# Two-layer trunk of feed-forward, state-space and gated linear-attention blocks

A Trainium2 kernel in Tile, and a series of changes to it. Each change is traced through the code, then its result is given.

`PLAN` runs six phases over 512 tokens of 1024 channels: four `ffn` phases, with `mix0` and `mix1` between them. `WeightStream` loads weight blocks into three raw slots and splits each into an F32R high and low part in seven-slot tags, and the activations are split the same way, so that `prod` and `rows` build each product from three matmuls that accumulate in PSUM. `tail` ends each phase by normalizing the accumulators, adding them to `x` and, where a phase follows, transposing its input into `hi` and `lo`, with two of the four token chunks left to that phase through `late`. `mix1` drives two generators, `work` for the projections and `steps` for the two head pairs, whose `levels` combine masked block products at doubling block sizes. Semaphores are generated from the tile accesses, and a tile takes its tag's slot at its first write once the earlier holder is released.

## The inputs

The reference program's inputs, by name, type and shape:

~~~text
x: float32 [1, 512, 1024]
norm_g: float32 [2, 6, 1024]
ffn_wg: float32 [2, 2, 1024, 2816]
ffn_wu: float32 [2, 2, 1024, 2816]
ffn_wd: float32 [2, 2, 2816, 1024]
even_w_in: float32 [1, 1024, 1536]
even_w_out: float32 [1, 1024, 1024]
s5_lam_re: float32 [1, 32, 64]
s5_lam_im: float32 [1, 32, 64]
s5_log_dt: float32 [1, 32]
s5_b_re: float32 [1, 32, 64, 16]
s5_b_im: float32 [1, 32, 64, 16]
s5_c_re: float32 [1, 32, 16, 64]
s5_c_im: float32 [1, 32, 16, 64]
s5_d: float32 [1, 512]
s5_w_glu: float32 [1, 512, 512]
sgu_norm_g: float32 [1, 512]
sgu_w: float32 [1, 4, 128, 128]
sgu_b: float32 [1, 4, 128]
odd_w_in: float32 [1, 1024, 2560]
odd_w_out: float32 [1, 1024, 1024]
pool_w: float32 [1, 4, 128, 128]
pool_scale: float32 [1, 512]
hgrn_lb: float32 [2, 512]
hgrn_onorm_g: float32 [1, 128]
~~~

## The kernel

This version passes the check below. Parts that the changes do not touch are left out, as marked.

~~~python
from contextlib import ExitStack
import numpy as np
import concourse.bass as bass
import concourse.tile as tile
from concourse import mybir
from concourse.masks import make_identity
F32 = mybir.dt.float32
F32R = mybir.dt.float32r
BF16 = mybir.dt.bfloat16
I32 = mybir.dt.int32
U8 = mybir.dt.uint8
AF = mybir.ActivationFunctionType
ALU = mybir.AluOpType
PSUM = bass.MemoryType.PSUM
P = 128
D = 1024
S = 512
NT = S // P
KC = D // P
DFF = 2816
NF = DFF // P
EPS = 1e-6
MAGIC = 1597463007 - 2147483648
NW = 7
NRAW = 3
LAST = 4
NG = 11
SIDE = 6
PLAN = [("ffn", 0, 0), ("mix0", 0), ("ffn", 0, 1), ("ffn", 1, 0), ("mix1", 1), ("ffn", 1, 1)]
def bcast_rows(ap, n=P):
    return bass.AP(ap.tensor, ap.offset, [[0, n]] + list(ap.ap))
class WeightStream:
    def __init__(self, nc, raw_pool, w_pool, blocks):
        self.nc, self.raw_pool, self.w_pool, self.blocks = nc, raw_pool, w_pool, blocks
        self.loaded = 0
        self.ready = 0
        self.raw = {}
        self.hi = {}
        self.lo = {}
    def load_to(self, n):
        while self.loaded < min(n, len(self.blocks)):
            i = self.loaded
            t = self.raw_pool.tile([P, 1024], F32, tag="raw", name=f"raw{i}")
            self.nc.sync.dma_start(t, self.blocks[i])
            self.raw[i] = t
            self.loaded += 1
    def prep_to(self, n):
        nc = self.nc
        while self.ready < min(n, len(self.blocks)):
# ... lines 50 to 52 left out
            hi = self.w_pool.tile([P, 1024], F32R, tag="whi", name=f"whi{i}")
            lo = self.w_pool.tile([P, 1024], F32R, tag="wlo", name=f"wlo{i}")
# ... lines 55 to 59 left out
    def get(self, i, ahead=None):
        self.prep_to(i + 1 if ahead is None else ahead)
        return self.hi[i], self.lo[i]
    def drop(self, i):
        self.hi.pop(i)
        self.lo.pop(i)
EXPC = (0.5000000014281457, 0.16666666722192697, 0.041666456872305246, 0.008333297080112975,
        0.0013934534247318222, 0.0001990043051848724)
SINC = (-0.1666666663000182, 0.008333331258194613, -0.00019840886053771096, 2.7526219478615407e-06,
        -2.3902349233051487e-08)
COSC = (-0.4999999999781816, 0.041666666497395304, -0.0013888884489787151, 2.4801059982473756e-05,
        -2.7525272027716247e-07, 1.99143991118511e-09)
TWO_PI = (6.28125, 0.001934051513671875, 1.255665914356996e-06)
ROUND = 12582912.0
def vexp(nc, dst, src, n, i):
    V = nc.vector
# ... lines 76 to 86 left out
class S5Tables:
    def __init__(self, trunk, pool):
        self.tr, self.pool, self.nc = trunk, pool, trunk.nc
        self.mats = trunk.tc.dram_tile([4, P, 2560], F32, name="s5_mats")
        self.phase = trunk.tc.dram_tile([4, P, 1024], F32, name="s5_phase")
        self.decay = trunk.cp.tile([P, 16], F32, tag="s5_decay", name="s5_decay")
    def build(self):
        nc, pool, tr = self.nc, self.pool, self.tr
        V, G = nc.vector, nc.gpsimd
        def buf(tag, nm):
            return pool.tile([P, 512], F32, tag=tag, name=f"s5_{nm}", bufs=5)
        sc = pool.tile([P, 11 * S], F32, tag="gb", name="s5_scratch")
# ... lines 99 to 102 left out
        nc.gpsimd.dma_start(bc, src[:, 64:576])
        cc = buf("gl", "cc")
        nc.gpsimd.dma_start(cc, src[:, 576:1088])
        yield
        lr, li, ldt, dsk = (par[:, 16 * k:16 * k + 16] for k in range(4))
        wk = buf("gh", "wk")
        def w32(k):
            return wk[:, 32 * k:32 * k + 32]
        def w16(k):
            return wk[:, 16 * k:16 * k + 16]
# ... lines 113 to 185 left out
        bb = buf("gh", "bb")
        t1b = buf("gl", "t1")
        t2b = buf("gl", "t2")
        def v16(ap):
            return ap.rearrange("p (j c) -> p j c", c=16)
        def bcl(ap):
            return ap.unsqueeze(2).to_broadcast([P, 16, 16])
# ... lines 193 to 205 left out
        cnr, cni = v16(cn[:, 0:256]), v16(cn[:, 256:512])
        rz = buf("gh", "rr"), buf("gl", "ri")
        zr, zi = sc[:, 0:512], sc[:, 512:1024]
        car, cai = sc[:, 1024:1664], sc[:, 1664:2304]
# ... lines 210 to 220 left out
            def fac(w):
                return w[:, j0:j0 + 4].unsqueeze(3).to_broadcast([P, 4, n, 16])
            def vec(w):
                return w[:, j0:j0 + 4].unsqueeze(2).to_broadcast([P, 4, n, 16])
# ... lines 225 to 230 left out
        for grp in range(4):
# ... lines 232 to 235 left out
            for q, z in enumerate((zr, zi)):
                for j in range(4):
                    nc.tensor.transpose(pm[:, q, P * j:P * j + P], z[:, P * j:P * j + P], tr.ident)
            for q, z in enumerate((zr, zi)):
                G.tensor_copy(rz[q].rearrange("p (j b n) -> p j b n", j=4, b=4),
# ... lines 241 to 257 left out
            for j in range(4):
                V.scalar_tensor_tensor(tv[:, j], tr.ident, dsk[:, j0 + j:j0 + j + 1], tv[:, j], ALU.mult, ALU.add)
            yield
            G.memset(e3r[:, :, 0], 1.0)
# ... lines 262 to 289 left out
class Trunk:
    def __init__(self, ctx, tc, a, out):
# ... lines 292 to 295 left out
        self.cp = ent(tc.tile_pool(name="cp", bufs=1))
        self.raw_pool = ent(tc.tile_pool(name="rawp", bufs=NRAW))
        self.w_pool = ent(tc.tile_pool(name="wp", bufs=NW))
        self.gp = ent(tc.tile_pool(name="gp", bufs=1))
        self.tp = ent(tc.tile_pool(name="tp", bufs=2))
        self.sp = ent(tc.tile_pool(name="sp", bufs=4))
        self.ps = ent(tc.tile_pool(name="ps", bufs=4, space=PSUM))
        blocks = []
        self.first = {}
        for ph in PLAN:
            self.first[ph] = len(blocks)
            blocks += self.phase_blocks(ph)
        self.ws = WeightStream(nc, self.raw_pool, self.w_pool, blocks)
        self.ident = self.cp.tile([P, P], F32, tag="ident", name="ident")
        make_identity(nc, self.ident)
        self.x = self.cp.tile([P, NT, D], F32, tag="x", name="x")
        self.hi = self.cp.tile([P, KC, S], F32R, tag="hT_hi", name="hT_hi")
        self.lo = self.cp.tile([P, KC, S], F32R, tag="hT_lo", name="hT_lo")
# ... lines 314 to 331 left out
    def bank2(self, name):
        return self.ps.tile([P, 2, 512], F32, tag="ps", name=name)
    def rstd(self, ss, scale, eps, nm):
        nc, sp = self.nc, self.sp
        hx = sp.tile([P, 1], F32, tag="hx", name=f"hx{nm}")
        nc.vector.tensor_scalar(hx, ss, 0.5 * scale, 0.5 * eps, ALU.mult, ALU.add)
        y = sp.tile([P, 1], F32, tag="y0", name=f"y0{nm}")
        nc.vector.tensor_scalar(y.bitcast(I32), hx.bitcast(I32), -0.5, float(MAGIC - (1 << 22)), ALU.mult, ALU.add)
        for k in range(3):
            t = sp.tile([P, 1], F32, tag="nt", name=f"nt{nm}_{k}")
            nc.vector.tensor_scalar(t, y, y, hx, ALU.mult, ALU.mult)
            y2 = sp.tile([P, 1], F32, tag=f"y{k + 1}", name=f"y{nm}_{k}")
            nc.vector.scalar_tensor_tensor(y2, t, -1.5, y, ALU.add, ALU.mult)
            y = y2
        return y
    def rstd_n(self, ss, n, scale, eps, nm):
        nc, sp = self.nc, self.sp
        def col(tag):
            return sp.tile([P, n], F32, tag=f"rn{tag}", name=f"rn{tag}{nm}", bufs=1)
        hx, y, t = col("h"), col("y"), col("t")
        nc.vector.tensor_scalar(hx, ss, 0.5 * scale, 0.5 * eps, ALU.mult, ALU.add)
        nc.vector.tensor_scalar(y.bitcast(I32), hx.bitcast(I32), -0.5, float(MAGIC - (1 << 22)), ALU.mult, ALU.add)
        for _ in range(3):
            nc.vector.tensor_mul(t, y, y)
            nc.vector.tensor_mul(t, t, hx)
            nc.vector.scalar_tensor_tensor(y, t, -1.5, y, ALU.add, ALU.mult)
        return y
    def sumsq(self, src, nm):
        nc = self.nc
        junk = self.tp.tile([P, 1024], BF16, tag="junk", name=f"junk{nm}", bufs=1)
        ss = self.sp.tile([P, 1], F32, tag="ss", name=f"ss{nm}")
        nc.scalar.activation(junk, src, AF.Square, accum_out=ss)
        return ss
    def load_gain(self, li, idx, tag, half=False):
        nc = self.nc
        g = self.gp.tile([P, D], F32, tag=tag, name=f"{tag}_{li}_{idx}")
        nc.gpsimd.dma_start(g, bcast_rows(self.a["norm_g"][li, idx]))
        return g
    def post_norm(self, c, ps, gain, half, nm):
        nc = self.nc
        y = ps.rearrange("p a b -> p (a b)")
        ss = self.sumsq(y, f"{nm}a{c}")
        k = 4.0 if half else 1.0
        r = self.rstd(ss, k / D, k * EPS, f"{nm}a{c}")
        t = self.tp.tile([P, D], F32, tag="t", name=f"t{nm}_{c}")
        nc.vector.scalar_tensor_tensor(t, y, r, gain, ALU.mult, ALU.mult)
        nc.vector.tensor_add(self.x[:, c, :], self.x[:, c, :], t)
    def pre_norm(self, c, gain, nm):
        nc = self.nc
        ss = self.sumsq(self.x[:, c, :], f"{nm}b{c}")
        r = self.rstd(ss, 1.0 / D, EPS, f"{nm}b{c}")
        xn = self.tp.tile([P, D], F32, tag="t", name=f"xn{nm}_{c}")
        nc.vector.scalar_tensor_tensor(xn, self.x[:, c, :], r, gain, ALU.mult, ALU.mult)
        return xn
    def turn(self, c, xn, nm):
        nc = self.nc
        pt = self.bank2(f"pt{nm}_{c}")
        v = pt.rearrange("p a (b t) -> p (a b) t", t=P)
        for k in range(KC):
            nc.tensor.transpose(v[:, k, :], xn[:, k * P:(k + 1) * P], self.ident)
        o = slice(P * c, P * c + P)
        nc.scalar.copy(self.hi[:, :, o], v)
        nc.vector.tensor_sub(self.lo[:, :, o], v, self.hi[:, :, o].bitcast(F32))
    def prod(self, out, sh, sl, mh, ml, start, stop):
        nc = self.nc
        nc.tensor.matmul(out, sh, mh, start=start, stop=False)
        nc.tensor.matmul(out, sh, ml, start=False, stop=False)
        nc.tensor.matmul(out, sl, mh, start=False, stop=stop)
    def tail(self, n, stat, first, ph, nxt):
        nc, ws = self.nc, self.ws
        li = ph[1]
        nm = "_".join(str(v) for v in ph)
        acc = [self.bank2(f"acc{nm}_{c}") for c in range(NT)]
        for f in range(n - LAST):
            wh, wl = ws.get(first + f, first + f + NW - 1)
            gh, gl = stat(f)
            for c in range(NT):
                self.rows(acc[c], gh[:, P * c:P * c + P], gl[:, P * c:P * c + P], wh, wl, f == 0, False)
            ws.drop(first + f)
        lastw = [ws.get(first + f, first + n) for f in range(n - LAST, n)]
        lasts = [stat(f) for f in range(n - LAST, n)]
        ws.prep_to(first + n + NW - LAST)
        xn = {}
        def s(c):
            for j in range(LAST):
                self.rows(acc[c], lasts[j][0][:, P * c:P * c + P], lasts[j][1][:, P * c:P * c + P], *lastw[j], False, j == LAST - 1)
        def chain(c):
            self.post_norm(c, acc[c], self.g_post, ph[0] == "ffn", nm)
            if c == 3:
                ws.prep_to(first + n + 4)
            if nxt is not None:
                xn[c] = self.pre_norm(c, self.g_pre, nm)
            else:
                nc.sync.dma_start(self.out[c * P:(c + 1) * P, :], self.x[:, c, :])
        s(0)
        chain(0)
        s(1)
        chain(1)
        s(2)
        if nxt is not None:
            self.turn(0, xn[0], nm)
        chain(2)
        s(3)
        for f in range(n - LAST, n):
            ws.drop(first + f)
        if nxt is not None:
            self.turn(1, xn[1], nm)
        chain(3)
        if nxt is not None:
            self.late = [lambda: self.turn(2, xn[2], nm), lambda: self.turn(3, xn[3], nm)]
    def rows(self, acc, gh, gl, wh, wl, start, stop):
        nc = self.nc
        for w, first in ((wh, start), (wl, False)):
            for h in range(2):
                nc.tensor.matmul(acc[:, h, :], gh, w[:, h * 512:(h + 1) * 512], start=first, stop=False)
        for h in range(2):
            nc.tensor.matmul(acc[:, h, :], gl, wh[:, h * 512:(h + 1) * 512], start=False, stop=stop)
    def chmajor(self, out, w, t0=0, t1=S, ks=range(KC)):
        kh, kl = (v.rearrange("p (k f) -> p k f", f=P) for v in w)
        for k in ks:
            self.prod(out[:, t0:t1], kh[:, k], kl[:, k], self.hi[:, k, t0:t1], self.lo[:, k, t0:t1],
                      k == 0, k == KC - 1)
    def lead(self, first, nm, sink):
        ws = self.ws
        w = [ws.get(first + i, first + i + 1) for i in range(2)]
        pg = [self.bank2(f"lead{nm}_0")]
        self.chmajor(pg[0][:, 0], w[0], 0, 256)
        self.chmajor(pg[0][:, 1], w[1], 0, 256)
        self.late[0]()
        w += [ws.get(first + i, first + i + 1) for i in range(2, 4)]
        pg.append(self.bank2(f"lead{nm}_1"))
        self.chmajor(pg[1][:, 0], w[2], 0, 256)
        self.chmajor(pg[1][:, 1], w[3], 0, 256)
        self.late[1]()
        for i in range(2):
            ws.prep_to(first + 2 * i + NW)
            for j in range(2):
                self.chmajor(pg[i][:, j], w[2 * i + j], 256, 512)
                ws.drop(first + 2 * i + j)
            sink(i, pg[i])
        ws.prep_to(first + 2 + NW)
    def ffn(self, ph, nxt):
# ... lines 474 to 477 left out
        with self.tc.tile_pool(name=f"ffn{nm}", bufs=1, reuse_waits="tile") as fp:
            ga = fp.tile([P, NG, S], F32, tag="ga", name=f"ga{nm}")
            side = None
            if ph == ("ffn", 0, 0):
                self.s5 = S5Tables(self, fp)
                side = self.s5.build()
                gb = None
            else:
                gb = fp.tile([P, NF - NG, S], F32, tag="gb", name=f"gb{nm}")
            def gslot(f):
                return ga[:, f] if f < NG else gb[:, f - NG]
            def act(f, pg):
                sg = fp.tile([P, S], F32, tag="sg", name=f"sg{nm}_{f}", bufs=2)
                nc.scalar.activation(sg, pg[:, 0, :], AF.Silu)
                nc.vector.tensor_mul(gslot(f), sg, pg[:, 1, :])
            self.lead(first, nm, act)
            self.g_post = self.load_gain(li, 2 * 2 * s + 1, "g_post")
            if nxt is not None:
                self.g_pre = self.load_gain(*self.pre_index(nxt), "g_pre")
            for f in range(2, NF):
                pg = self.bank2(f"gu{nm}_{f}")
                for j in range(2):
                    i = first + 2 * f + j
                    self.chmajor(pg[:, j], ws.get(i, i + NW - 1))
                    ws.drop(i)
                act(f, pg)
                if side is not None:
                    for _ in range(SIDE):
                        next(side, None)
                    if f == NG - 1:
                        for _ in side:
                            pass
                        gb = fp.tile([P, NF - NG, S], F32, tag="gb", name=f"gb{nm}")
            split = {}
            def stat(f):
                for e in range(f, min(f + 2, NF)):
                    if e not in split:
                        gh = fp.tile([P, S], F32R, tag="gh", name=f"gh{nm}_{e}", bufs=5)
                        gl = fp.tile([P, S], F32R, tag="gl", name=f"gl{nm}_{e}", bufs=5)
                        gv = gslot(e)
                        nc.scalar.copy(gh, gv)
                        nc.vector.tensor_sub(gl, gv, gh.bitcast(F32))
                        split[e] = gh, gl
                return split.pop(f)
            self.tail(NF, stat, first + 2 * NF, ph, nxt)
    def token_major(self, ph, blk, nm, sink, hooks=()):
        nc, ws = self.nc, self.ws
        w = [ws.get(blk + t, blk + t + 1) for t in range(4)]
        for c in range(NT):
            if c % 2 == 0:
                pv = self.bank2(f"{nm}_{c}")
            for k in range(KC):
                wh, wl = w[k // 2]
                o = slice((k % 2) * 512, (k % 2) * 512 + 512)
                self.prod(pv[:, c % 2, :], self.hi[:, k, P * c:P * c + P], self.lo[:, k, P * c:P * c + P], wh[:, o], wl[:, o],
                          k == 0, k == KC - 1)
            if c < len(hooks):
# ... lines 535 to 542 left out
    def mix0(self, ph, nxt):
        nc, ws = self.nc, self.ws
        V, G = nc.vector, nc.gpsimd
# ... lines 546 to 549 left out
        with self.tc.tile_pool(name="mix0", bufs=1, reuse_waits="tile") as mp:
            ng = mp.tile([P, 512], F32, tag="sgu_g", name="sgu_g")
            G.dma_start(ng, bcast_rows(self.a["sgu_norm_g"]))
            wst = mp.tile([P, 4, P], F32, tag="sgu_w", name="sgu_w")
            G.dma_start(wst, self.a["sgu_w"])
            bs = mp.tile([P, 4], F32, tag="sgu_b", name="sgu_b")
            G.dma_start(bs, self.a["sgu_b"])
            for h in range(4):
                G.affine_select(wst[:, h], wst[:, h], [[1, P]], ALU.is_ge, 0.0, base=0, channel_multiplier=-1)
            phases = {}
            def load_phase(g):
                phases[g] = mp.tile([P, 2, 512], F32, tag="phase", name=f"phase{g}", bufs=2)
                nc.gpsimd.dma_start(phases[g].rearrange("p a b -> p (a b)"), self.s5.phase[g])
            into, outof = {}, {}
            def load_into(g):
                into[g] = mp.tile([P, 2, 512], F32, tag="into", name=f"into{g}")
                nc.gpsimd.dma_start(into[g].rearrange("p a b -> p (a b)"), self.s5.mats[g][:, 0:1024])
            def load_outof(g):
                outof[g] = mp.tile([P, 3, 512], F32, tag="outof", name=f"outof{g}")
                nc.gpsimd.dma_start(outof[g].rearrange("p a b -> p (a b)"), self.s5.mats[g][:, 1024:2560])
# ... lines 570 to 573 left out
            vn = mp.tile([P, NT, 512], F32, tag="vn", name="vn")
            def sink_v(c, bank):
                nc.scalar.activation(vn[:, c], bank, AF.Gelu_apprx_tanh)
                st = self.sp.tile([P, 6], F32, tag="bst", name=f"bst{c}")
                V.bn_stats(st, vn[:, c])
                mv = self.sp.tile([P, 2], F32, tag="bmv", name=f"bmv{c}")
                V.bn_aggr(mv, st)
                r = self.rstd(mv[:, 1:2], 1.0, EPS, f"sgu{c}")
                V.tensor_scalar(vn[:, c], vn[:, c], mv[:, 0:1], r, ALU.subtract, ALU.mult)
                V.tensor_mul(vn[:, c], vn[:, c], ng)
            self.token_major(ph, first, "sv", sink_v, self.late)
            ut4 = mp.tile([P, 16, 4, 32], F32, tag="U", name="U")
            w = [ws.get(first + 4 + t, first + 5 + t) for t in range(4)]
            for tau in range(4):
                if tau % 2 == 0:
                    pu = self.bank2(f"pu{tau}")
                for k in range(KC):
                    wh, wl = w[k // 2]
                    o = slice((k % 2) * 512, (k % 2) * 512 + 512)
                    self.prod(pu[:, tau % 2, :], self.hi[:, k, tau::4], self.lo[:, k, tau::4],
                              wh[:, o], wl[:, o], k == 0, k == KC - 1)
                (nc.scalar.copy if tau % 2 else V.tensor_copy)(
                    ut4[:, :, tau], pu[:, tau % 2].rearrange("p (j c) -> p j c", c=32))
            for t in range(4):
                ws.drop(first + 4 + t)
            ws.prep_to(first + 12)
            UT = mp.tile([P, 16, P], F32, tag="UT", name="UT")
            for half in range(2):
                pt = self.bank2(f"ptu{half}")
                for j in range(8):
                    jj = 8 * half + j
                    nc.tensor.transpose(pt.rearrange("p a (j k) -> p (a j) k", k=P)[:, j],
                                        ut4[:, jj].rearrange("p t c -> p (t c)"), self.ident)
                nc.scalar.copy(UT[:, 8 * half:8 * half + 4].rearrange("p j k -> p (j k)"), pt[:, 0])
                V.tensor_copy(UT[:, 8 * half + 4:8 * half + 8].rearrange("p j k -> p (j k)"), pt[:, 1])
            yg = mp.tile([P, 4, S], F32, tag="U", name="yg")
            gate = mp.tile([P, NT, 512], F32, tag="gate", name="gate")
            X = {}
            def states(g):
                pv = self.bank2(f"pv{g}")
                m = into.pop(g)
                for q in range(2):
                    for jj in range(4):
                        o = slice(P * jj, P * jj + P)
                        nc.tensor.matmul(pv[:, q, o], m[:, q, o], UT[:, 4 * g + jj], start=True, stop=True)
                if g < 3:
                    load_into(g + 1)
                return pv
            def scans(g, pv):
# ... lines 623 to 626 left out
                tb = mp.tile([P, 512], F32, tag="tb", name=f"tb{g}")
                for nm, q1, q2, op in (("r", 0, 1, ALU.add), ("i", 1, 0, ALU.subtract)):
                    wt = mp.tile([P, 512], F32, tag=f"w{nm}", name=f"w{nm}{g}")
# ... lines 630 to 639 left out
                for eng, nm, a1, a2, op in ((G, "r", "r", "i", ALU.subtract), (V, "i", "i", "r", ALU.add)):
                    xt = mp.tile([P, 4, P + 1], F32, tag=f"X{nm}", name=f"X{nm}{g}", bufs=2)
                    eng.memset(xt[:, :, 0], 0.0)
                    eng.tensor_tensor(xt[:, :, 1:], w[a1], er3, ALU.mult)
                    t3 = mp.tile([P, 512], F32, tag="tb" if nm == "i" else "tc", name=f"ty{nm}{g}")
# ... lines 645 to 651 left out
            def outputs(g):
# ... lines 653 to 663 left out
                yk = mp.tile([P, 4, 4, 32], F32, tag="tc", name=f"yk{g}")
# ... lines 665 to 667 left out
            def turn_y(g, py, yk):
                for tau in range(4):
                    nc.tensor.transpose(py[:, 1, P * tau:P * tau + P], yk[:, tau].rearrange("p j c -> p (j c)"),
                                        self.ident)
                nc.scalar.copy(yg[:, g].rearrange("p (k t) -> p t k", t=4),
                               py[:, 1].rearrange("p (t k) -> p t k", t=4))
            wu = [ws.get(first + 8 + t, first + 9 + t) for t in range(4)]
            for c in range(NT):
                pv = states(c)
                pu = self.bank2(f"su{c}")
                for k in range(KC):
                    wh, wl = wu[k // 2]
                    o = slice((k % 2) * 512, (k % 2) * 512 + 512)
                    self.prod(pu[:, 0, :], self.hi[:, k, P * c:P * c + P], self.lo[:, k, P * c:P * c + P],
                              wh[:, o], wl[:, o], k == 0, k == KC - 1)
                scans(c, pv)
                nc.scalar.activation(gate[:, c], pu[:, 0], AF.Gelu_apprx_tanh)
                if c > 0:
                    turn_y(*outputs(c - 1))
# ... lines 687 to 689 left out
            def parts(k, src):
                nc.scalar.copy(self.hi[:, k], src)
                V.tensor_sub(self.lo[:, k], src, self.hi[:, k].bitcast(F32))
            def tok(ap):
                return ap.rearrange("p (c t) -> p c t", t=P)
            for g in range(3):
                parts(g, yg[:, g])
            for h in range(4):
# ... lines 698 to 700 left out
                nc.tensor.matmul(pS[:, h % 2], wst[:, h], vn[:, :, o], start=True, stop=True)
                V.scalar_tensor_tensor(gate[:, :, o], tok(pS[:, h % 2]), bs[:, h:h + 1], gate[:, :, o],
                                       ALU.add, ALU.mult)
            turn_y(*outputs(3))
            parts(3, yg[:, 3])
            for h in range(4):
                if h % 2 == 0:
                    pS = self.bank2(f"pg{h}")
                for c in range(NT):
                    nc.tensor.transpose(pS[:, h % 2, P * c:P * c + P], gate[:, c, P * h:P * h + P], self.ident)
                parts(4 + h, pS[:, h % 2])
            wgl = [ws.get(first + 12 + t, first + 13 + t) for t in range(2)]
            for o in range(4):
                if o % 2 == 0:
                    pg = self.bank2(f"glu{o}")
                for g in range(4):
                    wh, wl = wgl[g // 2]
                    q = slice((g % 2) * 512 + P * o, (g % 2) * 512 + P * o + P)
                    self.prod(pg[:, o % 2], wh[:, q], wl[:, q], self.hi[:, g], self.lo[:, g], g == 0, g == 3)
                sg = mp.tile([P, S], F32, tag="tc", name=f"sgm{o}")
                nc.scalar.activation(sg, pg[:, o % 2], AF.Sigmoid)
                V.tensor_mul(yg[:, o], yg[:, o], sg)
            for t in range(2):
                ws.drop(first + 12 + t)
            for o in range(4):
                parts(o, yg[:, o])
            order = (4, 5, 6, 7, 0, 1, 2, 3)
            self.tail(KC, lambda f: (self.hi[:, order[f]], self.lo[:, order[f]]), first + 14, ph, nxt)
    def masks(self):
        nc = self.nc
        G = nc.gpsimd
        self.mask = self.cp.tile([P, 8, P], U8, tag="mask", name="mask")
        with self.tc.tile_pool(name="maskp", bufs=2, reuse_waits="tile") as kp:
            nc.vector.tensor_copy(self.mask[:, 0], self.ident)
            for i in range(7):
                m = 1 << i
                nb = P // (2 * m)
                t = kp.tile([P, P], F32, tag="mk", name=f"mk{i}")
                v = t.rearrange("p (b x j) -> p b x j", x=2, j=m)
                G.memset(t, 1.0)
                G.memset(v[:, :, 0], 0.0)
                G.affine_select(v, v, [[-2 * m, nb], [0, 2], [0, m]], ALU.is_ge, 0.0, base=0, channel_multiplier=1)
                G.affine_select(v, v, [[2 * m, nb], [0, 2], [0, m]], ALU.is_ge, 0.0, base=m - 1,
                                channel_multiplier=-1)
                G.tensor_copy(self.mask[:, i + 1], t)
    def lower_bound(self):
        nc, sp = self.nc, self.sp
        V = nc.vector
        def col(nm, n=4):
            return sp.tile([P, n], F32, tag=f"lb{n}", name=f"lb_{nm}", bufs=10 if n == 4 else 4)
        raw = col("raw", 8)
        nc.gpsimd.dma_start(raw, self.a["hgrn_lb"])
        mx = col("mx")
        V.tensor_max(mx, raw[:, 0:4], raw[:, 4:8])
        d = col("d", 8)
        V.tensor_sub(d[:, 0:4], raw[:, 0:4], mx)
        V.tensor_sub(d[:, 4:8], raw[:, 4:8], mx)
        e = col("e", 8)
        n = col("n", 8)
        vexp(nc, e, d, n, raw)
        sm = col("sm")
        V.tensor_add(sm, e[:, 0:4], e[:, 4:8])
        V.reciprocal(sm, sm)
        V.tensor_mul(e[:, 0:4], e[:, 0:4], sm)
        V.tensor_mul(e[:, 4:8], e[:, 4:8], sm)
        self.lb = self.cp.tile([P, 8], F32, tag="lb", name="lb")
        V.tensor_add(self.lb[:, 0:4], e[:, 0:4], e[:, 4:8])
        V.tensor_sub(self.lb[:, 0:4], self.lb[:, 0:4], e[:, 0:4])
        V.tensor_scalar(self.lb[:, 4:8], self.lb[:, 0:4], -1.0, 1.0, ALU.mult, ALU.add)
    def chunks(self, blk, nm, sink):
        ws = self.ws
        w = [ws.get(blk + t, blk + t + 1) for t in range(4)]
        for c in range(NT):
            if c % 2 == 0:
                pv = self.bank2(f"{nm}_{c}")
            for k in range(KC):
                wh, wl = w[k // 2]
                o = slice((k % 2) * 512, (k % 2) * 512 + 512)
                self.prod(pv[:, c % 2, :], self.hi[:, k, P * c:P * c + P], self.lo[:, k, P * c:P * c + P],
                          wh[:, o], wl[:, o], k == 0, k == KC - 1)
                if k == 3:
                    yield
            if c == 3:
                for t in range(4):
                    ws.drop(blk + t)
                ws.prep_to(blk + 4 + NW - 1)
            elif c > 0:
                ws.prep_to(blk + 4 + c)
            sink(c, pv[:, c % 2, :])
            yield
    def mix1(self, ph, nxt):
        nc, ws = self.nc, self.ws
        V, G = nc.vector, nc.gpsimd
# ... lines 794 to 797 left out
        with self.tc.tile_pool(name="mix1", bufs=1, reuse_waits="tile") as mp:
            og = mp.tile([P, P], F32, tag="og", name="og")
            G.dma_start(og, bcast_rows(self.a["onorm_g"]))
            wp = mp.tile([P, 512], F32, tag="wp", name="wp")
            G.dma_start(wp, self.a["pool_w"])
            psc = mp.tile([P, 4], F32, tag="psc", name="psc")
            G.dma_start(psc, self.a["pool_scale"])
            inv = mp.tile([P, 16], F32, tag="inv", name="inv")
            for i in range(16):
                G.memset(inv[:, i:i + 1], 1.0 / (i + 1))
            v = mp.tile([P, NT, 512], F32, tag="v", name="v")
            gate = mp.tile([P, NT, 512], F32, tag="gate", name="gate")
            def pair_tile(tag, nm, bufs=2):
                return mp.tile([P, 2, S], F32, tag=tag, name=f"{tag}_{nm}", bufs=bufs)
            qe = pair_tile("qe", "x", 1)
            kef = pair_tile("ke", "x", 1)
            G.memset(qe, 0.0)
            G.memset(kef, 0.0)
            q, kk, F = ([pair_tile(t, p) for p in range(2)] for t in ("q", "k", "F"))
            done = []
            def prepare(h, pg):
                done.append(h)
                p, j = h // 2, h % 2
                f, k_, q_ = F[p][:, j], kk[p][:, j], q[p][:, j]
                nc.scalar.activation(f, pg[:, 0], AF.Sigmoid)
                nc.scalar.activation(q_, pg[:, 1], AF.Sigmoid)
                V.tensor_scalar(f, f, self.lb[:, 4 + h:5 + h], self.lb[:, h:h + 1], ALU.mult, ALU.add)
                V.tensor_scalar(k_, f, -1.0, 1.0, ALU.mult, ALU.add)
                V.tensor_mul(q_, q_, pg[:, 1])
            def cols(t, j, c, n=1):
                return t[:, j, P * c:P * (c + n)]
            def levels(p):
                ad = mp.tile([P, 2, S], F32, tag="ad", name=f"ad{p}")
                ao = mp.tile([P, 2, 6 * P], F32, tag="ao", name=f"ao{p}")
                R = pair_tile("R", p, 1)
# ... lines 833 to 835 left out
                def keep(i, pa):
                    V.copy_predicated(adv, self.mask[:, i].unsqueeze(1).to_broadcast([P, 8, P]),
                                      pa.rearrange("p h (c t) -> p (h c) t", t=P))
                def diag(ke, qe, nm):
                    pa = self.bank2(f"pa{p}_{nm}")
                    for j in range(2):
                        for c in range(NT):
                            nc.tensor.matmul(cols(pa, j, c), cols(ke, j, c), cols(qe, j, c), start=True, stop=True)
                    return pa
                def view(t, m):
                    return t.rearrange("p h (b x m) -> p (h b) x m", x=2, m=m)
                pa = diag(k_, q_, "d")
                i, m = 0, 1
                while m <= 256:
                    fv, rv, qv, kv = (view(t, m) for t in (F_, R, q_, k_))
                    V.tensor_mul(view(qe, m)[:, :, 1], qv[:, :, 1], fv[:, :, 1])
                    if m > 1:
                        ke = kef
                        V.tensor_mul(view(ke, m)[:, :, 0], kv[:, :, 0], rv[:, :, 0])
                    else:
                        ke = k_
                    if pa is not None:
                        keep(i, pa)
                    if m < 256:
                        if m == 1:
                            G.memset(rv[:, :, 1], 1.0)
                            G.tensor_copy(rv[:, :, 0], fv[:, :, 1])
                        else:
                            G.tensor_mul(rv[:, :, 0], rv[:, :, 0],
                                         fv[:, :, 1, m - 1].unsqueeze(2).to_broadcast([P, S // m, m]))
# ... lines 866 to 869 left out
                    if m < P:
                        pa = diag(ke, qe, m)
                    elif m == P:
                        pb = self.bank2(f"pb{p}")
                        for j in range(2):
                            for c in range(2):
                                nc.tensor.matmul(cols(pb, j, c), cols(ke, j, 2 * c), cols(qe, j, 2 * c + 1),
                                                 start=True, stop=True)
                        nc.scalar.copy(ao[:, :, 0:256], pb[:, :, 0:256])
                        pa = None
                    else:
                        pb = self.bank2(f"pc{p}")
                        for j in range(2):
                            for c in range(2):
                                nc.tensor.matmul(cols(pb, j, 2 * c, 2), cols(ke, j, c), cols(qe, j, 2, 2),
                                                 start=True, stop=True)
                        nc.scalar.copy(ao[:, :, 256:768], pb)
# ... lines 887 to 890 left out
                ss = mp.tile([P, 8], F32, tag="oss", name=f"oss{p}")
                for j in range(2):
                    h = 2 * p + j
                    for t in range(NT):
                        for s_ in range(t + 1):
                            lhs = cols(ad, j, t) if s_ == t else cols(ao, j, where[s_, t])
                            nc.tensor.matmul(cols(po, j, t), lhs, v[:, s_, P * h:P * h + P],
                                             start=s_ == 0, stop=s_ == t)
                    for t in range(NT):
                        junk = self.tp.tile([P, P], BF16, tag="junk", name=f"ojunk{h}_{t}", bufs=1)
# ... lines 901 to 903 left out
                for j in range(2):
                    h = 2 * p + j
                    for t in range(NT):
                        o = gate[:, t, P * h:P * h + P]
                        rc = r[:, 4 * j + t:4 * j + t + 1]
                        if p == 0:
                            V.tensor_scalar(cols(q_, j, t), cols(po, j, t), rc, None, ALU.mult)
                        else:
                            V.scalar_tensor_tensor(o, cols(po, j, t), rc, o, ALU.mult, ALU.mult)
                yield
            def steps():
                for p in range(2):
                    while len(done) < 2 * p + 2:
                        yield
                    yield from levels(p)
            def parts(k, src):
                nc.scalar.copy(self.hi[:, k], src)
                V.tensor_sub(self.lo[:, k], src, self.hi[:, k].bitcast(F32))
            d = []
            def work():
# ... lines 924 to 931 left out
                        self.chmajor(pg[:, j], w, ks=range(4, 8))
                        ws.drop(i)
                        if j == 0:
                            yield
                    prepare(h, pg)
                    yield
                def sink_g(c, b):
                    nc.scalar.activation(gate[:, c], b, AF.Sigmoid)
                    V.tensor_mul(gate[:, c], gate[:, c], b)
                    gv = gate[:, c].rearrange("p (h k) -> p h k", k=P)
                    G.tensor_mul(gv, gv, og.unsqueeze(1).to_broadcast([P, 4, P]))
                yield from self.chunks(first + 12, "zg", sink_g)
                for j in range(2):
                    o = gate[:, :, P * j:P * j + P]
                    V.tensor_mul(o, o, q[0][:, j].rearrange("p (c k) -> p c k", k=P))
                d.append(pair_tile("q", "pool0"))
                d.append(pair_tile("k", "pool1"))
                ws_ = pair_tile("F", "pool2")
                for gi in range(4):
                    i = first + 16 + gi
                    if gi % 2 == 0:
                        pg = self.bank2(f"zp{gi}")
                    w = ws.get(i, i + NW - 1)
                    self.chmajor(pg[:, gi % 2], w, ks=range(0, 4))
                    yield
                    self.chmajor(pg[:, gi % 2], w, ks=range(4, 8))
                    ws.drop(i)
# ... lines 959 to 976 left out
            for gi in range(4):
                if gi % 2 == 0:
                    pp = self.bank2(f"pp{gi}")
                nc.tensor.matmul(pp[:, gi % 2], wp[:, P * gi:P * gi + P], d[gi // 2][:, gi % 2], start=True, stop=True)
                nc.scalar.activation(self.hi[:, gi], pp[:, gi % 2], AF.Copy, scale=psc[:, gi:gi + 1])
                V.scalar_tensor_tensor(self.lo[:, gi], pp[:, gi % 2], psc[:, gi:gi + 1], self.hi[:, gi].bitcast(F32),
                                       ALU.mult, ALU.subtract)
            for _ in st:
                pass
            for h in range(4):
                if h % 2 == 0:
                    pS = self.bank2(f"pd{h}")
                for c in range(NT):
                    nc.tensor.transpose(pS[:, h % 2, P * c:P * c + P], gate[:, c, P * h:P * h + P], self.ident)
                parts(4 + h, pS[:, h % 2])
            self.tail(KC, lambda f: (self.hi[:, f], self.lo[:, f]), first + 20, ph, nxt)
    def pre_index(self, ph):
        return (ph[1], 4 * ph[2]) if ph[0] == "ffn" else (ph[1], 2)
    def run(self):
        nc = self.nc
        for c in range(NT):
            nc.scalar.dma_start(self.x[:, c, :], self.a["x"][c * P:(c + 1) * P, :])
        self.g_pre = self.load_gain(*self.pre_index(PLAN[0]), "g_pre")
        self.ws.load_to(NRAW)
        xn = {}
        self.masks()
        self.lower_bound()
        for c in range(2):
            xn[c] = self.pre_norm(c, self.g_pre, "in")
            self.turn(c, xn[c], "in")
        self.ws.prep_to(2)
        for c in range(2, NT):
            xn[c] = self.pre_norm(c, self.g_pre, "in")
        self.late = [lambda: self.turn(2, xn[2], "in"), lambda: self.turn(3, xn[3], "in")]
        for i, ph in enumerate(PLAN):
            nxt = PLAN[i + 1] if i + 1 < len(PLAN) else None
            getattr(self, ph[0])(ph, nxt)
_PAIR = {
    "s5_lam_re": lambda v: v.reshape(16, 2, 64).transpose(1, 2, 0).reshape(P, 16),
    "s5_lam_im": lambda v: v.reshape(16, 2, 64).transpose(1, 2, 0).reshape(P, 16),
    "s5_log_dt": lambda v: np.repeat(v.reshape(16, 2).T, 64, axis=0),
    "s5_d": lambda v: np.tile(v.reshape(16, 32).T, (4, 1)),
# ... lines 1019 to 1023 left out
_LAYOUT = {
# ... lines 1025 to 1044 left out
_NAMES = {"wg": "ffn_wg", "wu": "ffn_wu", "wd": "ffn_wd", "even_in": "even_w_in", "even_out": "even_w_out",
          "glu": "s5_w_glu", "odd_cm": "odd_w_in", "odd_tm": "odd_w_in", "odd_out": "odd_w_out",
          "onorm_g": "hgrn_onorm_g"}
def kernel(**inputs):
    import concourse.bacc as bacc
    from concourse.bass_utils import run_bass_kernel_spmd
    nc = bacc.Bacc("TRN2", target_bir_lowering=False, num_devices=1)
    arrays, a = {}, {}
    for name, lay in _LAYOUT.items():
        if name == "s5":
            v = np.concatenate([f(np.asarray(inputs[n])) for n, f in _PAIR.items()], axis=1)
        else:
            v = np.ascontiguousarray(lay(np.asarray(inputs[_NAMES.get(name, name)])))
        arrays[f"in_{name}_dram"] = v
        a[name] = nc.dram_tensor(f"in_{name}_dram", v.shape, mybir.dt.from_np(v.dtype), kind="ExternalInput").ap()
    out = nc.dram_tensor("out_0_dram", (S, D), F32, kind="ExternalOutput").ap()
    with tile.TileContext(nc) as tc:
        with ExitStack() as ctx:
            Trunk(ctx, tc, a, out).run()
    r = run_bass_kernel_spmd(nc, [arrays], core_ids=[0])
    return r.results[0]["out_0_dram"].reshape(1, S, D)
~~~

## The check

Each version is built for the chip and then run in the instruction-level simulator with its race detector on. The run must end, and the outputs must be finite and agree with the reference within bounds. A version can fail by a data race (a PSUM bank conflict among them), a semaphore race, a deadlock, NaN or inf, wrong values, a read of memory that it has not written, or a refusal by the build. The simulator fills memory that was never written with NaN and refuses most reads of bytes that still belong to an earlier tile. Tile gives a tile its slot at its first write; tiles of one tag take their slots in the order in which the code first writes them, while other ready work may be reordered; a deadlock over slots is found when the kernel is built.

## Change 1, to the kernel above

~~~diff
--- before.py
+++ after.py
@@ -491,6 +491,9 @@
                 nc.scalar.activation(sg, pg[:, 0, :], AF.Silu)
                 nc.vector.tensor_mul(gslot(f), sg, pg[:, 1, :])
             self.lead(first, nm, act)
+            if ph == PLAN[0]:
+                self.masks(fp)
+                self.lower_bound()
             self.g_post = self.load_gain(li, 2 * 2 * s + 1, "g_post")
             if nxt is not None:
                 self.g_pre = self.load_gain(*self.pre_index(nxt), "g_pre")
@@ -726,7 +729,7 @@
                 parts(o, yg[:, o])
             order = (4, 5, 6, 7, 0, 1, 2, 3)
             self.tail(KC, lambda f: (self.hi[:, order[f]], self.lo[:, order[f]]), first + 14, ph, nxt)
-    def masks(self):
+    def masks(self, pool):
         nc = self.nc
         G = nc.gpsimd
         self.mask = self.cp.tile([P, 8, P], U8, tag="mask", name="mask")
@@ -999,8 +1002,6 @@
         self.g_pre = self.load_gain(*self.pre_index(PLAN[0]), "g_pre")
         self.ws.load_to(NRAW)
         xn = {}
-        self.masks()
-        self.lower_bound()
         for c in range(2):
             xn[c] = self.pre_norm(c, self.g_pre, "in")
             self.turn(c, xn[c], "in")
~~~

The calls to `masks` and `lower_bound` move from the start of `run` to the first `ffn` phase, after `lead`, and `masks` gains a `pool` argument that its body does not use. Two things are to be checked: whether the `maskp` pool, now opened while `fp` is open, gets space that no live tile of `fp` needs, and whether `self.mask` and `self.lb` are written before `mix1` reads them.

`maskp` has one tag, "mk", with two slots of 512 bytes per partition, 1 KiB in all. It is a pool of its own, and the argument `pool` is never touched, so no tag of `fp` shares its slots. The printed tags of `fp` take 22 + 22 + 4 + 10 + 10 = 68 KiB. With `maskp` that is 69 KiB, under the 70 KiB that the printed tags of `mix0` take beside the same outer pools. The seven "mk" tiles rotate: from the third on, each new one needs only the `G.tensor_copy(self.mask[:, i + 1], t)` of two turns before, and no line reads one after the `with` ends. Space for `fp` is therefore safe.

`PLAN[0]` is `("ffn", 0, 0)`, which occurs once, and `("mix1", 1)` is the fifth entry. `self.mask` and `self.lb` lie in `cp`, which stays open. Slice 0 and slices 1 to 7 fill all eight rows of the mask, and columns 0:4 and 4:8 fill `lb`. The readers, `keep` and `prepare`, are traced in `mix1`, four phases after that `ffn`, so the writes come first.

Verdict: it passes the check.

Result: the version passed the check.

## Change 2, to the kernel above

~~~diff
--- before.py
+++ after.py
@@ -941,9 +941,6 @@
                     gv = gate[:, c].rearrange("p (h k) -> p h k", k=P)
                     G.tensor_mul(gv, gv, og.unsqueeze(1).to_broadcast([P, 4, P]))
                 yield from self.chunks(first + 12, "zg", sink_g)
-                for j in range(2):
-                    o = gate[:, :, P * j:P * j + P]
-                    V.tensor_mul(o, o, q[0][:, j].rearrange("p (c k) -> p c k", k=P))
                 d.append(pair_tile("q", "pool0"))
                 d.append(pair_tile("k", "pool1"))
                 ws_ = pair_tile("F", "pool2")
~~~

The loop in `work` that multiplies the first two heads' columns of `gate` by `q[0]` is removed. Two things are to be checked: whether the tile `pool0` takes its slot of tag "q" only after the last access to the tile that held it, and whether the `gate` columns of heads 0 and 1 still receive the normalized outputs that `levels(0)` stores before they are transposed.

Tag "q" has two slots, taken by `q[0]` and `q[1]`. The removed loop holds no `yield`, so `work` and `steps` interleave as they did with it. The accesses of `levels(0)` to `q[0]`, which that loop relied on having been traced, therefore still precede `pair_tile("q", "pool0")`. The last of them is now the store `V.tensor_scalar(cols(q_, j, t), cols(po, j, t), rc, None, ALU.mult)`, and `pool0` takes its slot after it.

For `gate`, `sink_g` writes the activated gate times `og` into all four heads' columns. In `levels`, the branch for p = 1 multiplies the normalized output into `o`, a slice of `gate`, for heads 2 and 3. The branch for p = 0 stores its output in `q_` and leaves `o` alone. The removed `V.tensor_mul` was the only line that carried those outputs into columns 0 to 255 of `gate`.

The transposes then send these columns through `parts(4, ...)` and `parts(5, ...)`, so two of the eight blocks that `tail` contracts hold the gate without the attention output. Every value is finite, but `x` and the final output are wrong.

Verdict: it gives wrong values.

Result: the version gave wrong values.

~~~text
output 0 (1, 512, 1024): relative error 5.198e-01 (under 2e-2 is asked for); farthest at (0, 229, 711): -0.9410443902015686 for 4.169887065887451
~~~

## Change 3, on top of change 1

~~~diff
--- before.py
+++ after.py
@@ -733,19 +733,23 @@
         nc = self.nc
         G = nc.gpsimd
         self.mask = self.cp.tile([P, 8, P], U8, tag="mask", name="mask")
-        with self.tc.tile_pool(name="maskp", bufs=2, reuse_waits="tile") as kp:
-            nc.vector.tensor_copy(self.mask[:, 0], self.ident)
-            for i in range(7):
-                m = 1 << i
-                nb = P // (2 * m)
-                t = kp.tile([P, P], F32, tag="mk", name=f"mk{i}")
-                v = t.rearrange("p (b x j) -> p b x j", x=2, j=m)
-                G.memset(t, 1.0)
-                G.memset(v[:, :, 0], 0.0)
-                G.affine_select(v, v, [[-2 * m, nb], [0, 2], [0, m]], ALU.is_ge, 0.0, base=0, channel_multiplier=1)
-                G.affine_select(v, v, [[2 * m, nb], [0, 2], [0, m]], ALU.is_ge, 0.0, base=m - 1,
-                                channel_multiplier=-1)
-                G.tensor_copy(self.mask[:, i + 1], t)
+        G.tensor_copy(self.mask[:, 0], self.ident)
+        for i in range(7):
+            m = 1 << i
+            nb = P // (2 * m)
+            t = pool.tile([P, P], F32, tag="gl", name=f"mk{i}", bufs=5)
+            v = t.rearrange("p (b x j) -> p b x j", x=2, j=m)
+            G.memset(t, 1.0)
+            G.memset(v[:, :, 0], 0.0)
+            if nb > 1:
+                v = v[:, :, 1]
+                lo, hi = [[-2 * m, nb], [0, m]], [[2 * m, nb], [0, m]]
+            else:
+                v = v[:, 0, 1]
+                lo = hi = [[0, m]]
+            G.affine_select(v, v, lo, ALU.is_ge, 0.0, base=0, channel_multiplier=1)
+            G.affine_select(v, v, hi, ALU.is_ge, 0.0, base=m - 1, channel_multiplier=-1)
+            G.tensor_copy(self.mask[:, i + 1], t)
     def lower_bound(self):
         nc, sp = self.nc, self.sp
         V = nc.vector
~~~

`masks` now builds its `mk` tiles in the `ffn` pool under tag "gl", copies `ident` on GpSimd, and applies `affine_select` only to the upper half of each block. Two things are to be checked: whether the "gl" slots pass from the `mk` tiles to the later "gl" tiles without a cyclic wait, and whether the narrowed patterns leave every element of `t` with its former value before the copy to `self.mask`.

`masks(fp)` asks for seven `mk` tiles under tag "gl", whose every request says `bufs=5`. A tile of 512 bytes fits a slot sized for the 2 KiB tiles. Each `mk` tile is written and read within its own turn, by GpSimd alone, and ends with `G.tensor_copy(self.mask[:, i + 1], t)`. `mk5` and `mk6` thus need only copies already earlier in that queue. `build` is a generator first advanced in the loop over `f`, after `masks` returns, so `cc` and the later "gl" tiles come behind all seven. No `mk` tile waits for one of them, so no circle forms.

For the patterns, `G.memset(t, 1.0)` writes all 128 columns, and `G.memset(v[:, :, 0], 0.0)` clears the lower halves. The full selects could only write their fill, 0.0, or keep the zero there, so skipping that half changes nothing. On the upper half the dropped dimension had step 0, so the conditions remain p ≥ 2mb and p ≤ 2mb + m − 1. With m = 64, `nb` is 1 and b is 0, so `[[0, m]]` gives the same tests. Copying the zeros and ones of `ident` to U8 on GpSimd is exact.

Verdict: it passes the check.

Result: the version passed the check.
